# A change to a kernel

A Trainium2 kernel in raw Bass for eight cores. Each change is traced through the code before it is run; then its result is given, and at the end why.

## The inputs

From the reference program:

~~~python
D_MODEL = 1024
BATCH = 16
SEQ = 2048
DEPTH = 1
P_DIM = 256
LRU_WIDTH = 1024
LRU_HEADS = 8
LRU_HEAD_DIM = LRU_WIDTH // LRU_HEADS
CONV_WIDTH = 4
LRU_C = 8.0
POOL_WIDTH = D_MODEL // 2
POOL_WINDOWS = (2, 4, 8, 16)
POOL_GROUPS = len(POOL_WINDOWS)
POOL_GROUP_DIM = POOL_WIDTH // POOL_GROUPS
MAX_WIN = max(POOL_WINDOWS)
IN_COLS = 2 * LRU_WIDTH + 2 * POOL_WIDTH + 2 * D_MODEL
EPS = 1e-6
def setup_inputs(seed: int = 0) -> dict:
    key = jax.random.key(seed)
    ks = jax.random.split(key, 24)
    f32 = jnp.float32
    def nrm(k, shape, fan_in):
        return jax.random.normal(k, shape, f32) * (fan_in ** -0.5)
    x = jax.random.normal(ks[0], (BATCH, SEQ, D_MODEL), f32)
    p = jax.random.normal(ks[1], (DEPTH, BATCH, SEQ, P_DIM), f32)
    norm_g = 1.0 + 0.05 * jax.random.normal(ks[2], (DEPTH, D_MODEL), f32)
    w_in = nrm(ks[3], (DEPTH, D_MODEL, IN_COLS), D_MODEL)
    conv_w = nrm(ks[4], (DEPTH, CONV_WIDTH, LRU_WIDTH), CONV_WIDTH)
    conv_b = 0.02 * jax.random.normal(ks[5], (DEPTH, LRU_WIDTH), f32)
    lru_w_a = nrm(ks[6], (DEPTH, LRU_HEADS, LRU_HEAD_DIM, LRU_HEAD_DIM), LRU_HEAD_DIM)
    lru_b_a = 0.02 * jax.random.normal(ks[7], (DEPTH, LRU_HEADS, LRU_HEAD_DIM), f32)
    lru_w_x = nrm(ks[8], (DEPTH, LRU_HEADS, LRU_HEAD_DIM, LRU_HEAD_DIM), LRU_HEAD_DIM)
    lru_b_x = 0.02 * jax.random.normal(ks[9], (DEPTH, LRU_HEADS, LRU_HEAD_DIM), f32)
    u = jax.random.uniform(ks[10], (DEPTH, LRU_WIDTH), f32, 0.9, 0.999)
    sa = u ** (1.0 / LRU_C)
    lru_lambda = jnp.log(sa) - jnp.log1p(-sa)
    pool_w = nrm(ks[11], (DEPTH, POOL_GROUPS, POOL_GROUP_DIM, POOL_GROUP_DIM), POOL_GROUP_DIM)
    pool_scale = 1.0 + 0.1 * jax.random.normal(ks[12], (DEPTH, POOL_WIDTH), f32)
    w_proj_lru = nrm(ks[13], (DEPTH, LRU_WIDTH, D_MODEL), LRU_WIDTH)
    w_proj_pool = nrm(ks[14], (DEPTH, POOL_WIDTH, D_MODEL), POOL_WIDTH)
    w_out = nrm(ks[15], (DEPTH, D_MODEL, D_MODEL), D_MODEL)
    ple_norm_g = 1.0 + 0.05 * jax.random.normal(ks[16], (DEPTH, D_MODEL), f32)
    w_ple_gate = nrm(ks[17], (DEPTH, D_MODEL, D_MODEL), D_MODEL)
    w_ple_proj = nrm(ks[18], (DEPTH, P_DIM, D_MODEL), P_DIM)
    final_g = 1.0 + 0.05 * jax.random.normal(ks[19], (D_MODEL,), f32)
    return {
        "x": x, "p": p, "norm_g": norm_g, "w_in": w_in,
        "conv_w": conv_w, "conv_b": conv_b,
        "lru_w_a": lru_w_a, "lru_b_a": lru_b_a, "lru_w_x": lru_w_x, "lru_b_x": lru_b_x,
        "lru_lambda": lru_lambda, "pool_w": pool_w, "pool_scale": pool_scale,
        "w_proj_lru": w_proj_lru, "w_proj_pool": w_proj_pool, "w_out": w_out,
        "ple_norm_g": ple_norm_g, "w_ple_gate": w_ple_gate, "w_ple_proj": w_ple_proj,
        "final_g": final_g,
    }
~~~

## The kernel

This version passes the check below. Parts that the changes do not touch are left out, as marked.

~~~python
import numpy as np
from contextlib import ExitStack
import concourse.bass as bass
import concourse.mybir as mybir
from concourse.bass_utils import run_bass_kernel_spmd
F32 = mybir.dt.float32
BF16 = mybir.dt.bfloat16
AF = mybir.ActivationFunctionType
ALU = mybir.AluOpType
NCORES = 8
SEQ = 2048
D = 1024
PD = 256
NSEQ = 2
T = 256
NT = NSEQ * SEQ // T
NQ = 4 * NT
MLAG = 6
GLAG = 2
LAST = NQ + MLAG
U = 128
NU = NSEQ * SEQ // U
EPS = 1e-6
WINS = (2, 4, 8, 16)
NB1, NB2 = 8, 6
XA, GA, XB, GB = 0, 8, 16, 20
CW, CB, BA, BX, LAM, PSC, G1 = 0, 32, 40, 48, 56, 64, 68
NCST = 76
HBA, HBX, HPSC, CH, MH, TMP = 76, 84, 92, 96, 104, 105
def ring1():
    place = {}
    for q in range(LAST):
        names = []
        if q < NQ:
            names.append(("xa", q))
        if 0 <= q - GLAG < NQ:
            names.append(("ga", q - GLAG))
        if 0 <= q - MLAG < NQ:
            names.append(("ma", q - MLAG))
        if q < NQ:
            names.append(("cv", q))
        if 0 <= q - MLAG < NQ:
            names.append(("mb", q - MLAG))
        if q < NQ:
            names.append(("xb", q // 2) if q % 2 == 0 else ("gb", q // 2))
        if q % 2 == 0 and 0 <= q // 2 - 1 < NQ // 2:
            names.append(("pw", q // 2 - 1))
        if q < NQ:
            names += [("r", q), ("i", q)]
        if 0 <= q - MLAG < NQ:
            names += [("pl", q - MLAG), ("pp", q - MLAG)]
        for name in names:
            place[name] = len(place)
    return place
def ring2():
    place = {}
    for t in range(NU + 2):
        if t < NU:
            place["d0", t] = len(place)
            place["d1", t] = len(place)
        if t >= 2:
            for name in ("g0", "e0", "g1", "e1"):
                place[name, t - 2] = len(place)
    return place
def build_program():
# ... lines 66 to 88 left out
    with ExitStack() as st:
        sb = lambda name, shape, dty: st.enter_context(nc.sbuf_tensor(name, shape, dty))
        sem = lambda name: st.enter_context(nc.semaphore(name))
# ... lines 92 to 96 left out
        w_m = sb("w_m_sb", [128, 16, 8, 128], BF16)
        w_pl = sb("w_pl_sb", [128, 8, 8, 128], BF16)
        w_pp = sb("w_pp_sb", [128, 8, 4, 128], BF16)
        hT = [sb("hT%d" % i, [128, 8, T], BF16) for i in range(3)]
        ya = [sb("ya%d" % i, [128, 8, T], BF16) for i in range(2)]
        yb = [sb("yb%d" % i, [128, 4, T], BF16) for i in range(2)]
        tha = sb("tha", [128, 2, T], F32)
        thb = sb("thb", [128, 2, T], F32)
        mT = [sb("mT%d" % i, [128, 2, T], BF16) for i in range(2)]
        with ExitStack() as s1:
            sb1 = lambda name, shape, dty: s1.enter_context(nc.sbuf_tensor(name, shape, dty))
            ps1 = lambda name, shape, dty: s1.enter_context(nc.psum_tensor(name, shape, dty))
            w_f = sb1("w_f_sb", [128, 24, 8, 128], BF16)
            w_a = sb1("w_a_sb", [128, 8, 128], BF16)
            w_x = sb1("w_x_sb", [128, 8, 128], BF16)
            pw = sb1("pw_sb", [128, 4, 128], BF16)
            identf = sb1("identf", [128, 128], F32)
            dg = sb1("dg", [128, 4, 8, 128], BF16)
            rk = sb1("rk", [128, 4, 15], F32)
            xin = sb1("xin", [128, D], F32)
            xT = [sb1("xT%d" % i, [128, 2, T], F32) for i in range(3)]
            rbc = [sb1("rbc%d" % i, [128, T], F32) for i in range(2)]
            xs = [sb1("xs%d" % i, [128, 2, T + 3], BF16) for i in range(3)]
            xcb = [sb1("xcb%d" % i, [128, 2, T], BF16) for i in range(2)]
            bx = [sb1("bx%d" % i, [128, 2, T], F32) for i in range(3)]
            ba = [sb1("ba%d" % i, [128, 2, T], F32) for i in range(3)]
            be = [sb1("be%d" % i, [128, 2, T], F32) for i in range(3)]
            thi = [sb1("thi%d" % i, [128, 2, T], F32) for i in range(2)]
# ... lines 125 to 127 left out
            pb3 = sb1("pb3", [128, 2, T + 15], F32)
            sgb = sb1("sgb", [128, 2, T], F32)
            diffb = sb1("diffb", [128, 2, T], BF16)
            halo_a = sb1("halo_a", [128, NSEQ, 8, 3], BF16)
            halo_b = sb1("halo_b", [128, NSEQ, 4, 15], F32)
            carry = sb1("carry", [128, NSEQ, 8], F32)
            bank1 = [ps1("ps%d" % i, [128, 2, T], F32) for i in range(NB1)]
        with ExitStack() as s2:
            sb2 = lambda name, shape, dty: s2.enter_context(nc.sbuf_tensor(name, shape, dty))
            ps2 = lambda name, shape, dty: s2.enter_context(nc.psum_tensor(name, shape, dty))
# ... lines 138 to 155 left out
        d_wa, d_wx, d_pw = sem("d_wa"), sem("d_wx"), sem("d_pw")
        d_ma, d_mb, d_pl, d_pp = sems("d_ma", 4), sems("d_mb", 4), sems("d_pl", 4), sems("d_pp", 4)
        d_scrw, d_xT, d_rbc, d_m = sem("d_scrw"), sems("d_xT", 3), sems("d_rbc", 2), sems("d_m", 2)
        p_idf, p_rk, p_zero, v_cst, a_sp, v_ch, v_id, v_dg = [sem(n) for n in "p_idf p_rk p_zero v_cst a_sp v_ch v_id v_dg".split()]
        a_ss, p_rs, v_h = sem("a_ss"), sem("p_rs"), sem("v_h")
        p_xs, a_xs, p_ha, a_xc, a_xcb = sem("p_xs"), sem("a_xs"), sem("p_ha"), sem("a_xc"), sem("a_xcb")
        a_thr, a_thi, a_a, a_e2, p_cl, a_sq = [sem(n) for n in "a_thr a_thi a_a a_e2 p_cl a_sq".split()]
        v_xi, v_u, v_sc, p_ca, a_tg, v_tg, v_ya = [sem(n) for n in "v_xi v_u v_sc p_ca a_tg v_tg v_ya".split()]
        p_xb, a_xb, p_hb, v_pl, v_mean, v_df = [sem(n) for n in "p_xb a_xb p_hb v_pl v_mean v_df".split()]
# ... lines 165 to 171 left out
        emptied1 = {}
        for q in range(NQ):
            emptied1["xa", q] = a_xs, q + 1
            emptied1["ga", q] = v_tg, q + 1
            emptied1["cv", q] = a_xc, 2 * q + 2
            emptied1["r", q] = a_thr, 2 * q + 2
            emptied1["i", q] = a_thi, 2 * q + 2
            emptied1["ma", q] = a_tm, 2 * q + 1
# ... lines 180 to 194 left out
        def filled1(e, what, i):
            u = use1[what, i]
            e.wait_ge(full1[u % NB1], u // NB1 + 1)
            return bank1[u % NB1]
        def claim1(e, what, i):
            u = use1[what, i]
            if u >= NB1:
                s, n = emptied1[by_place1[u - NB1]]
                e.wait_ge(s, n)
            return bank1[u % NB1], full1[u % NB1]
        def filled2(e, what, t):
            u = use2[what, t]
            e.wait_ge(full2[u % NB2], u // NB2 + 1)
            return bank2[u % NB2]
        def emptied_by_phase1(e, b):
            s, n = emptied1[by_place1[max(u for u in by_place1 if u % NB1 == b)]]
            e.wait_ge(s, n)
        def claim2(e, what, t):
            u = use2[what, t]
            if u >= NB2:
                s, n = emptied2[by_place2[u - NB2]]
                e.wait_ge(s, n)
            else:
                emptied_by_phase1(e, u)
            return bank2[u % NB2], full2[u % NB2]
        def col(c):
            return cst[:, c:c + 1]
        def flat(t):
            return t[:].rearrange("p c t -> p (c t)")
        def rows2(t):
            j = t // 2
            return j % NSEQ, (j // NSEQ) * T + (t % 2) * U
        with nc.Block() as block:
            @block.sync
            def _(e):
                def load_xin(i):
                    seq, r0 = rows2(i)
                    if i >= 1:
                        e.wait_ge(a_ss, i)
                    e.dma_start(out=xin[:], in_=x_d[seq, r0:r0 + U, :]).then_inc(d_xin, 16)
                def load_xT(k):
                    if k >= 3:
                        e.wait_ge(v_h, 2 * (k - 2))
                    e.dma_start(out=xT[k % 3][:], in_=xT_d[k // 4, :, 2 * (k % 4):2 * (k % 4) + 2, :]).then_inc(d_xT[k % 3], 16)
                def spread_rstd(j):
                    e.wait_ge(p_rs, 2 * j + 2)
                    e.dma_start(out=r_scr[j].rearrange("(h p) -> p h", p=128), in_=stat1[:, 1, j, :],
                                allow_slow_non_contiguous=True).then_inc(d_rst, 16)
                    e.wait_ge(d_rst, 16 * (j + 1))
                    if j >= 2:
                        e.wait_ge(v_h, 8 * (j - 1))
                    e.dma_start(out=rbc[j % 2][:], in_=r_scr[j].partition_broadcast(128)).then_inc(d_rbc[j % 2], 16)
# ... lines 247 to 311 left out
            def _(e):
                def load_f(blk, s):
                    e.dma_start(out=w_f[:, blk:blk + 2], in_=w_in_d[blk:blk + 2].rearrange("b p k n -> p b k n")).then_inc(s, 16)
# ... lines 315 to 328 left out
                def rstd(src, dst, a_sem, a_n, p_sem, i, n):
                    e.wait_ge(a_sem, a_n)
                    e.tensor_scalar(out=dst, in0=src, scalar1=1.0 / D, scalar2=EPS, op0=ALU.mult,
                                    op1=ALU.add).then_inc(p_sem, 1)
                    e.wait_ge(p_sem, 2 * i + 1)
                    e.tensor_tensor(out=dst, in0=dst, in1=col(MH).broadcast_to([128, n]), op=ALU.pow).then_inc(p_sem, 1)
# ... lines 335 to 359 left out
                for g, kw in enumerate(WINS):
                    for pos in range(kw - 1):
                        e.memset(rk[:, g, pos:pos + 1], 1.0 / (pos + 1)).then_inc(p_rk, 1)
                e.memset(pb3[:], 0.0).then_inc(p_zero, 1)
                for q in range(LAST):
                    j, s = q // 4, q % 4
                    seq = j % NSEQ
                    p = q - GLAG
                    if q < NQ:
                        x = xs[q % 3]
                        if q >= 3:
                            filled1(e, "cv", q - 3)
                        if q >= 8:
                            e.wait_ge(p_ha, q - 7)
                        e.tensor_copy(out=x[:, :, 0:3], in_=halo_a[:, seq, 2 * s:2 * s + 2, :]).then_inc(p_xs, 1)
                        e.wait_ge(a_xs, q + 1)
                        e.wait_ge(p_xs, q + 1)
                        e.tensor_copy(out=halo_a[:, seq, 2 * s:2 * s + 2, :], in_=x[:, :, T:T + 3]).then_inc(p_ha, 1)
                    if 0 <= p < NQ:
                        e.wait_ge(v_sc, 2 * p + 2)
                        e.tensor_copy(out=carry[:, (p // 4) % NSEQ, 2 * (p % 4):2 * (p % 4) + 2],
                                      in_=be[p % 3][:, :, T - 1]).then_inc(p_ca, 1)
                    if q < NQ and q % 2 == 0:
                        g = q // 2
                        G = 2 * (g % 2)
# ... lines 385 to 389 left out
                        e.wait_ge(a_xb, g + 1)
                        e.wait_ge(p_xb, g + 1)
                        e.tensor_copy(out=halo_b[:, seq, G:G + 2, :], in_=xbs[:, :, T:T + 15]).then_inc(p_hb, 1)
                    if q < NQ:
                        e.wait_ge(a_e2, q + 1)
                        e.tensor_scalar(out=flat(be[q % 3]), in0=flat(be[q % 3]), scalar1=1.0, scalar2=0.0, op0=ALU.min,
                                        op1=ALU.max).then_inc(p_cl, 1)
                    if s == 0 and j + 1 < NT:
                        rstd(stat1[:, 0, j + 1, :], stat1[:, 1, j + 1, :], a_ss, 2 * j + 4, p_rs, j + 1, 2)
                def load_pT(t):
                    b = t % 3
                    if t >= 3:
                        u = use2["e1", t - 3]
                        e.wait_ge(full2[u % NB2], u // NB2 + 1)
                    e.dma_start(out=pT[b][:], in_=pT_d[t]).then_inc(d_pT[b], 16)
# ... lines 405 to 419 left out
            def _(e):
                def project(what, i, w, blk, src, nk):
                    bank, full = claim1(e, what, i)
                    for c in range(2):
                        for k in range(nk):
                            ins = e.matmul(bank[:, c, :], lhsT=w[:, blk + c, k, :], rhs=src[:, k, :], start=(k == 0),
                                           stop=(k == nk - 1))
                    ins.then_inc(full, 1)
                for q in range(LAST):
                    j, s = q // 4, q % 4
                    p, n = q - GLAG, q - MLAG
                    if q < NQ:
                        if s == 0:
                            e.wait_ge(v_h, 8 * (j + 1))
                        if j == 0:
                            e.wait_ge(d_xa[s], 16)
                        project("xa", q, w_f, XA + 2 * s, hT[j % 3], 8)
                    if 0 <= p < NQ:
                        if p < 4:
                            e.wait_ge(d_ga[p], 16)
                        project("ga", p, w_f, GA + 2 * (p % 4), hT[p // 4 % 3], 8)
                    if 0 <= n < NQ:
                        if n < 4:
                            e.wait_ge(d_ma[n], 16)
                        project("ma", n, w_m, 2 * (n % 4), hT[n // 4 % 3], 8)
                    if q < NQ:
                        bank, full = claim1(e, "cv", q)
                        if q == 0:
                            e.wait_ge(v_dg, 32)
                        e.wait_ge(p_xs, q + 1)
                        e.wait_ge(a_xs, q + 1)
                        for c in range(2):
                            for tap in range(4):
                                ins = e.matmul(bank[:, c, :], lhsT=dg[:, tap, 2 * s + c, :], rhs=xs[q % 3][:, c, tap:tap + T],
                                               start=(tap == 0), stop=(tap == 3))
                        ins.then_inc(full, 1)
                    if 0 <= n < NQ:
                        if n < 4:
                            e.wait_ge(d_mb[n], 16)
                        project("mb", n, w_m, 8 + 2 * (n % 4), hT[n // 4 % 3], 8)
                    if q < NQ and q % 2 == 0:
                        if q < 4:
                            e.wait_ge(d_xb[q // 2], 16)
                        project("xb", q // 2, w_f, XB + 2 * (q // 2 % 2), hT[j % 3], 8)
                    if q < NQ and q % 2 == 1:
                        if q < 4:
                            e.wait_ge(d_gb[q // 2], 16)
                        project("gb", q // 2, w_f, GB + 2 * (q // 2 % 2), hT[j % 3], 8)
                    g = q // 2 - 1
                    if q % 2 == 0 and 0 <= g < NQ // 2:
                        bank, full = claim1(e, "pw", g)
# ... lines 471 to 473 left out
                        for c in range(2):
                            ins = e.matmul(bank[:, c, :], lhsT=pw[:, 2 * (g % 2) + c, :], rhs=diffb[:, c, :], start=True, stop=True)
                        ins.then_inc(full, 1)
                    if q < NQ:
                        e.wait_ge(a_xcb, q + 1)
                        for what, w, d in (("r", w_a, d_wa), ("i", w_x, d_wx)):
                            if q == 0:
                                e.wait_ge(d, 16)
                            bank, full = claim1(e, what, q)
                            for c in range(2):
                                ins = e.matmul(bank[:, c, :], lhsT=w[:, 2 * s + c, :], rhs=xcb[q % 2][:, c, :], start=True,
                                               stop=True)
                            ins.then_inc(full, 1)
                    if 0 <= n < NQ:
                        jm = n // 4
                        if n < 4:
                            e.wait_ge(d_pl[n], 16)
                            e.wait_ge(d_pp[n], 16)
                        if n % 4 == 0:
                            e.wait_ge(v_ya, 4 * jm + 4)
                        project("pl", n, w_pl, 2 * (n % 4), ya[jm % 2], 8)
                        if n % 4 == 0:
# ... lines 496 to 542 left out
            def _(e):
                def square(i):
                    e.wait_ge(d_xin, 16 * (i + 1))
                    e.activation(out=xin[:], in_=xin[:], func=AF.Square,
                                 accum_out=stat1[:, 0, i // 2, i % 2:i % 2 + 1]).then_inc(a_ss, 1)
# ... lines 548 to 555 left out
                for q in range(LAST):
                    j, s = q // 4, q % 4
                    p, n = q - GLAG, q - MLAG
                    if s == 0 and j + 1 < NT:
                        square(2 * j + 2)
                    if q < NQ:
                        if q >= 3:
                            filled1(e, "cv", q - 3)
                            e.wait_ge(p_ha, q - 2)
                        bank = filled1(e, "xa", q)
                        e.activation(out=xs[q % 3][:, :, 3:T + 3], in_=bank[:], func=AF.Copy).then_inc(a_xs, 1)
                    if q % 2 == 0 and q >= 2 and q <= NQ:
                        for i in (q - 2, q - 1):
                            e.wait_ge(p_cl, i + 1)
                            e.activation(out=flat(be[i % 3]), in_=flat(be[i % 3]), func=AF.Sqrt, scale=-1.0,
                                         bias=1.0).then_inc(a_sq, 1)
                    if 0 <= p < NQ:
                        bank = filled1(e, "ga", p)
                        if p >= 2:
                            e.wait_ge(v_ya, p - 1)
                        e.activation(out=thg[p % 2][:], in_=bank[:], func=AF.Tanh, scale=0.5).then_inc(a_tg, 1)
                    if 0 <= n < NQ:
                        bank = filled1(e, "ma", n)
                        if n >= 1:
                            e.wait_ge(v_m, n)
                        e.activation(out=tha[:], in_=bank[:], func=AF.Tanh, scale=0.5).then_inc(a_tm, 1)
                    if q < NQ:
                        bank = filled1(e, "cv", q)
                        if q >= 3:
                            e.wait_ge(v_sc, 2 * (q - 2))
                        for c in range(2):
                            e.activation(out=bx[q % 3][:, c, :], in_=bank[:, c, :], func=AF.Identity,
                                         bias=col(CB + 2 * s + c)).then_inc(a_xc, 1)
                        e.wait_ge(a_xc, 2 * q + 2)
                        if q >= 2:
                            filled1(e, "i", q - 2)
                        e.activation(out=flat(xcb[q % 2]), in_=flat(bx[q % 3]), func=AF.Copy).then_inc(a_xcb, 1)
                    if 0 <= n < NQ:
                        bank = filled1(e, "mb", n)
                        e.activation(out=thb[:], in_=bank[:], func=AF.Tanh, scale=0.5).then_inc(a_tm, 1)
                    if q < NQ and q % 2 == 0:
                        bank = filled1(e, "xb", q // 2)
# ... lines 598 to 601 left out
                    if q < NQ and q % 2 == 1:
                        bank = filled1(e, "gb", q // 2)
                        if q >= 2:
                            e.wait_ge(v_yb, 2 * (q // 2))
                        e.activation(out=sgb[:], in_=bank[:], func=AF.Tanh, scale=0.5).then_inc(a_sg, 1)
                    if q < NQ:
                        bank = filled1(e, "r", q)
                        for c in range(2):
                            e.activation(out=ba[q % 3][:, c, :], in_=bank[:, c, :], func=AF.Tanh, scale=0.5,
                                         bias=col(HBA + 2 * s + c)).then_inc(a_thr, 1)
                        bank = filled1(e, "i", q)
                        if q >= 2:
                            e.wait_ge(v_xi, q - 1)
                        for c in range(2):
                            e.activation(out=thi[q % 2][:, c, :], in_=bank[:, c, :], func=AF.Tanh, scale=0.5,
                                         bias=col(HBX + 2 * s + c)).then_inc(a_thi, 1)
                        e.wait_ge(a_thr, 2 * q + 2)
                        for c in range(2):
                            e.activation(out=ba[q % 3][:, c, :], in_=ba[q % 3][:, c, :], func=AF.Exp,
                                         scale=col(CH + 2 * s + c), bias=col(CH + 2 * s + c)).then_inc(a_a, 1)
                        e.wait_ge(a_a, 2 * q + 2)
                        if q >= 3:
                            e.wait_ge(v_ya, q - 2)
                            e.wait_ge(p_ca, q - 2)
                        e.activation(out=flat(be[q % 3]), in_=flat(ba[q % 3]), func=AF.Square).then_inc(a_e2, 1)
                    if s == 0 and j + 1 < NT:
                        square(2 * j + 3)
                for t in range(NU + 2):
# ... lines 630 to 657 left out
            def _(e):
                def norm(j, i):
                    k = 4 * j + i
                    if i == 0:
                        e.wait_ge(d_rbc[j % 2], 16 * (j // 2 + 1))
                    e.wait_ge(d_xT[k % 3], 16 * (k // 3 + 1))
                    for c in range(2):
                        e.scalar_tensor_tensor(out=hT[j % 3][:, 2 * i + c, :], in0=xT[k % 3][:, c, :],
                                               scalar=col(G1 + 2 * i + c), in1=rbc[j % 2][:], op0=ALU.mult,
                                               op1=ALU.mult).then_inc(v_h, 1)
                e.wait_ge(p_idf, 2)
                e.tensor_copy(out=ident[:], in_=identf[:]).then_inc(v_id, 1)
                e.wait_ge(d_cst, 16)
                e.tensor_scalar(out=cst[:, HBA:HBA + 16], in0=cst[:, BA:BA + 16], scalar1=0.5, scalar2=None,
                                op0=ALU.mult).then_inc(v_cst, 1)
                e.tensor_scalar(out=cst[:, HPSC:HPSC + 4], in0=cst[:, PSC:PSC + 4], scalar1=0.5, scalar2=None,
                                op0=ALU.mult).then_inc(v_cst, 1)
                for tap in range(4):
                    for c in range(8):
                        e.tensor_scalar(out=dg[:, tap, c, :], in0=identf[:], scalar1=col(CW + tap * 8 + c), scalar2=None,
                                        op0=ALU.mult).then_inc(v_dg, 1)
                e.wait_ge(a_sp, 2)
                e.tensor_scalar(out=cst[:, CH:CH + 8], in0=cst[:, TMP:TMP + 8], scalar1=-4.0, scalar2=None,
                                op0=ALU.mult).then_inc(v_ch, 1)
                for i in range(4):
                    norm(0, i)
                e.wait_ge(v_cst, 2)
                for q in range(LAST + 1):
                    n = q - MLAG - 1
                    if 0 <= n < NQ:
# ... lines 688 to 692 left out
                        e.scalar_tensor_tensor(out=thb[:], in0=thb[:], scalar=1.0, in1=bank[:], op0=ALU.add,
                                               op1=ALU.mult).then_inc(v_mb, 1)
                        e.wait_ge(v_ma, n + 1)
                        e.wait_ge(v_mb, n + 1)
                        if n >= 2:
                            e.wait_ge(d_m[n % 2], 16 * (n // 2))
                        e.tensor_tensor(out=mT[n % 2][:], in0=tha[:], in1=thb[:], op=ALU.add).then_inc(v_m, 1)
                    if q % 2 == 1 and q < NQ + 1:
                        g = q // 2
                        G = 2 * (g % 2)
                        first = g // 2 < NSEQ
# ... lines 704 to 711 left out
                        L = T + 15
# ... lines 713 to 743 left out
                    if q % 2 == 1 and 0 <= (q - 3) // 2 < NQ // 2:
                        g = (q - 3) // 2
                        G = 2 * (g % 2)
# ... lines 747 to 753 left out
                    if q % 2 == 0 and 0 <= q // 2 - 1 < NQ // 2:
# ... lines 755 to 757 left out
                        e.scalar_tensor_tensor(out=sgb[:], in0=sgb[:], scalar=1.0, in1=bank[:], op0=ALU.add,
                                               op1=ALU.mult).then_inc(v_sg, 1)
                    jh = (q + 2) // 4
                    if q % 4 in (2, 3) and 1 <= jh < NT:
                        if jh >= 3 and q % 4 == 2:
                            filled1(e, "mb", 4 * (jh - 3) + 3)
                        for i in ((0, 1) if q % 4 == 2 else (2, 3)):
                            norm(jh, i)
                    p = q - GLAG
                    if 0 <= p < NQ:
                        sp, seq = p % 4, (p // 4) % NSEQ
                        e.wait_ge(a_sq, p + 1)
                        e.wait_ge(v_xi, p + 1)
                        e.scalar_tensor_tensor(out=bx[p % 3][:], in0=bx[p % 3][:], scalar=0.5, in1=be[p % 3][:], op0=ALU.mult,
                                               op1=ALU.mult).then_inc(v_u, 1)
                        e.wait_ge(v_u, p + 1)
                        e.wait_ge(a_a, 2 * p + 2)
                        if p >= 8:
                            e.wait_ge(p_ca, p - 7)
                        for c in range(2):
                            e.tensor_tensor_scan(out=be[p % 3][:, c, :], data0=ba[p % 3][:, c, :], data1=bx[p % 3][:, c, :],
                                                 initial=carry[:, seq, 2 * sp + c:2 * sp + c + 1], op0=ALU.mult,
                                                 op1=ALU.add).then_inc(v_sc, 1)
                        bank = bank1[use1["ga", p] % NB1]
                        e.wait_ge(a_tg, p + 1)
                        e.scalar_tensor_tensor(out=thg[p % 2][:], in0=thg[p % 2][:], scalar=1.0, in1=bank[:], op0=ALU.add,
                                               op1=ALU.mult).then_inc(v_tg, 1)
                        e.wait_ge(v_sc, 2 * p + 2)
                        e.wait_ge(v_tg, p + 1)
                        if p >= 8 and sp == 0:
                            filled1(e, "pl", 4 * (p // 4 - 2) + 3)
                        e.scalar_tensor_tensor(out=ya[p // 4 % 2][:, 2 * sp:2 * sp + 2, :], in0=be[p % 3][:], scalar=0.5,
                                               in1=thg[p % 2][:], op0=ALU.mult, op1=ALU.mult).then_inc(v_ya, 1)
                    if q < NQ:
                        e.wait_ge(a_thi, 2 * q + 2)
                        e.wait_ge(a_xcb, q + 1)
                        e.scalar_tensor_tensor(out=bx[q % 3][:], in0=thi[q % 2][:], scalar=1.0, in1=bx[q % 3][:], op0=ALU.add,
                                               op1=ALU.mult).then_inc(v_xi, 1)
                for t in range(NU + 2):
                    if t < NU:
# ... lines 798 to 830 left out
_CACHE = {}
# ... lines 832 to 844 left out
    xa, ga, xb, gb, mab = np.split(w_in, [1024, 2048, 2560, 3072], axis=1)
# ... lines 846 to 867 left out
    return out.astype(np.float32, copy=False)
~~~

## The check

Each version is built for the chip and then run in the instruction-level simulator with its race detector on. The run must end, and the outputs must be finite and agree with the reference within bounds. A version can fail by a data race, a semaphore race, a deadlock, NaN or inf, wrong values, a read of memory that it has not written, or a refusal by the build. The simulator fills memory that was never written with NaN and refuses most reads of bytes that still belong to an earlier tile.

## Change 1, to the kernel above

~~~diff
--- before.py
+++ after.py
@@ -15,8 +15,9 @@
 T = 256
 NT = NSEQ * SEQ // T
 NQ = 4 * NT
-MLAG = 6
-GLAG = 2
+MLAG = 7
+RLAG = 1
+GLAG = 3
 LAST = NQ + MLAG
 U = 128
 NU = NSEQ * SEQ // U
@@ -33,20 +34,18 @@
         names = []
         if q < NQ:
             names.append(("xa", q))
+        if 0 <= q - RLAG < NQ:
+            names += [("r", q - RLAG), ("i", q - RLAG)]
         if 0 <= q - GLAG < NQ:
             names.append(("ga", q - GLAG))
         if 0 <= q - MLAG < NQ:
             names.append(("ma", q - MLAG))
-        if q < NQ:
-            names.append(("cv", q))
         if 0 <= q - MLAG < NQ:
             names.append(("mb", q - MLAG))
         if q < NQ:
             names.append(("xb", q // 2) if q % 2 == 0 else ("gb", q // 2))
         if q % 2 == 0 and 0 <= q // 2 - 1 < NQ // 2:
             names.append(("pw", q // 2 - 1))
-        if q < NQ:
-            names += [("r", q), ("i", q)]
         if 0 <= q - MLAG < NQ:
             names += [("pl", q - MLAG), ("pp", q - MLAG)]
         for name in names:
@@ -97,7 +96,7 @@
         w_m = sb("w_m_sb", [128, 16, 8, 128], BF16)
         w_pl = sb("w_pl_sb", [128, 8, 8, 128], BF16)
         w_pp = sb("w_pp_sb", [128, 8, 4, 128], BF16)
-        hT = [sb("hT%d" % i, [128, 8, T], BF16) for i in range(3)]
+        hT = [sb("hT%d" % i, [128, 8, T], BF16) for i in range(4)]
         ya = [sb("ya%d" % i, [128, 8, T], BF16) for i in range(2)]
         yb = [sb("yb%d" % i, [128, 4, T], BF16) for i in range(2)]
         tha = sb("tha", [128, 2, T], F32)
@@ -111,14 +110,13 @@
             w_x = sb1("w_x_sb", [128, 8, 128], BF16)
             pw = sb1("pw_sb", [128, 4, 128], BF16)
             identf = sb1("identf", [128, 128], F32)
-            dg = sb1("dg", [128, 4, 8, 128], BF16)
             rk = sb1("rk", [128, 4, 15], F32)
             xin = sb1("xin", [128, D], F32)
             xT = [sb1("xT%d" % i, [128, 2, T], F32) for i in range(3)]
             rbc = [sb1("rbc%d" % i, [128, T], F32) for i in range(2)]
-            xs = [sb1("xs%d" % i, [128, 2, T + 3], BF16) for i in range(3)]
+            xs = [sb1("xs%d" % i, [128, 2, T + 3], F32) for i in range(2)]
             xcb = [sb1("xcb%d" % i, [128, 2, T], BF16) for i in range(2)]
-            bx = [sb1("bx%d" % i, [128, 2, T], F32) for i in range(3)]
+            bx = [sb1("bx%d" % i, [128, 2, T], F32) for i in range(4)]
             ba = [sb1("ba%d" % i, [128, 2, T], F32) for i in range(3)]
             be = [sb1("be%d" % i, [128, 2, T], F32) for i in range(3)]
             thi = [sb1("thi%d" % i, [128, 2, T], F32) for i in range(2)]
@@ -128,7 +126,7 @@
             pb3 = sb1("pb3", [128, 2, T + 15], F32)
             sgb = sb1("sgb", [128, 2, T], F32)
             diffb = sb1("diffb", [128, 2, T], BF16)
-            halo_a = sb1("halo_a", [128, NSEQ, 8, 3], BF16)
+            halo_a = sb1("halo_a", [128, NSEQ, 8, 3], F32)
             halo_b = sb1("halo_b", [128, NSEQ, 4, 15], F32)
             carry = sb1("carry", [128, NSEQ, 8], F32)
             bank1 = [ps1("ps%d" % i, [128, 2, T], F32) for i in range(NB1)]
@@ -156,9 +154,9 @@
         d_wa, d_wx, d_pw = sem("d_wa"), sem("d_wx"), sem("d_pw")
         d_ma, d_mb, d_pl, d_pp = sems("d_ma", 4), sems("d_mb", 4), sems("d_pl", 4), sems("d_pp", 4)
         d_scrw, d_xT, d_rbc, d_m = sem("d_scrw"), sems("d_xT", 3), sems("d_rbc", 2), sems("d_m", 2)
-        p_idf, p_rk, p_zero, v_cst, a_sp, v_ch, v_id, v_dg = [sem(n) for n in "p_idf p_rk p_zero v_cst a_sp v_ch v_id v_dg".split()]
+        p_idf, p_rk, p_zero, v_cst, a_sp, v_ch, v_id = [sem(n) for n in "p_idf p_rk p_zero v_cst a_sp v_ch v_id".split()]
         a_ss, p_rs, v_h = sem("a_ss"), sem("p_rs"), sem("v_h")
-        p_xs, a_xs, p_ha, a_xc, a_xcb = sem("p_xs"), sem("a_xs"), sem("p_ha"), sem("a_xc"), sem("a_xcb")
+        p_xs, a_xs, p_ha, v_cv, a_xcb = sem("p_xs"), sem("a_xs"), sem("p_ha"), sem("v_cv"), sem("a_xcb")
         a_thr, a_thi, a_a, a_e2, p_cl, a_sq = [sem(n) for n in "a_thr a_thi a_a a_e2 p_cl a_sq".split()]
         v_xi, v_u, v_sc, p_ca, a_tg, v_tg, v_ya = [sem(n) for n in "v_xi v_u v_sc p_ca a_tg v_tg v_ya".split()]
         p_xb, a_xb, p_hb, v_pl, v_mean, v_df = [sem(n) for n in "p_xb a_xb p_hb v_pl v_mean v_df".split()]
@@ -173,7 +171,6 @@
         for q in range(NQ):
             emptied1["xa", q] = a_xs, q + 1
             emptied1["ga", q] = v_tg, q + 1
-            emptied1["cv", q] = a_xc, 2 * q + 2
             emptied1["r", q] = a_thr, 2 * q + 2
             emptied1["i", q] = a_thi, 2 * q + 2
             emptied1["ma", q] = a_tm, 2 * q + 1
@@ -366,15 +363,20 @@
                     seq = j % NSEQ
                     p = q - GLAG
                     if q < NQ:
-                        x = xs[q % 3]
-                        if q >= 3:
-                            filled1(e, "cv", q - 3)
+                        x = xs[q % 2]
+                        if q >= 2:
+                            e.wait_ge(v_cv, 8 * (q - 1))
                         if q >= 8:
                             e.wait_ge(p_ha, q - 7)
                         e.tensor_copy(out=x[:, :, 0:3], in_=halo_a[:, seq, 2 * s:2 * s + 2, :]).then_inc(p_xs, 1)
                         e.wait_ge(a_xs, q + 1)
                         e.wait_ge(p_xs, q + 1)
                         e.tensor_copy(out=halo_a[:, seq, 2 * s:2 * s + 2, :], in_=x[:, :, T:T + 3]).then_inc(p_ha, 1)
+                    r = q - RLAG
+                    if 0 <= r < NQ:
+                        e.wait_ge(a_e2, r + 1)
+                        e.tensor_scalar(out=flat(be[r % 3]), in0=flat(be[r % 3]), scalar1=1.0, scalar2=0.0, op0=ALU.min,
+                                        op1=ALU.max).then_inc(p_cl, 1)
                     if 0 <= p < NQ:
                         e.wait_ge(v_sc, 2 * p + 2)
                         e.tensor_copy(out=carry[:, (p // 4) % NSEQ, 2 * (p % 4):2 * (p % 4) + 2],
@@ -390,10 +392,6 @@
                         e.wait_ge(a_xb, g + 1)
                         e.wait_ge(p_xb, g + 1)
                         e.tensor_copy(out=halo_b[:, seq, G:G + 2, :], in_=xbs[:, :, T:T + 15]).then_inc(p_hb, 1)
-                    if q < NQ:
-                        e.wait_ge(a_e2, q + 1)
-                        e.tensor_scalar(out=flat(be[q % 3]), in0=flat(be[q % 3]), scalar1=1.0, scalar2=0.0, op0=ALU.min,
-                                        op1=ALU.max).then_inc(p_cl, 1)
                     if s == 0 and j + 1 < NT:
                         rstd(stat1[:, 0, j + 1, :], stat1[:, 1, j + 1, :], a_ss, 2 * j + 4, p_rs, j + 1, 2)
                 def load_pT(t):
@@ -433,38 +431,38 @@
                             e.wait_ge(v_h, 8 * (j + 1))
                         if j == 0:
                             e.wait_ge(d_xa[s], 16)
-                        project("xa", q, w_f, XA + 2 * s, hT[j % 3], 8)
+                        project("xa", q, w_f, XA + 2 * s, hT[j % 4], 8)
+                    r = q - RLAG
+                    if 0 <= r < NQ:
+                        e.wait_ge(a_xcb, r + 1)
+                        for what, w, d in (("r", w_a, d_wa), ("i", w_x, d_wx)):
+                            if r == 0:
+                                e.wait_ge(d, 16)
+                            bank, full = claim1(e, what, r)
+                            for c in range(2):
+                                ins = e.matmul(bank[:, c, :], lhsT=w[:, 2 * (r % 4) + c, :], rhs=xcb[r % 2][:, c, :], start=True,
+                                               stop=True)
+                            ins.then_inc(full, 1)
                     if 0 <= p < NQ:
                         if p < 4:
                             e.wait_ge(d_ga[p], 16)
-                        project("ga", p, w_f, GA + 2 * (p % 4), hT[p // 4 % 3], 8)
+                        project("ga", p, w_f, GA + 2 * (p % 4), hT[p // 4 % 4], 8)
                     if 0 <= n < NQ:
                         if n < 4:
                             e.wait_ge(d_ma[n], 16)
-                        project("ma", n, w_m, 2 * (n % 4), hT[n // 4 % 3], 8)
-                    if q < NQ:
-                        bank, full = claim1(e, "cv", q)
-                        if q == 0:
-                            e.wait_ge(v_dg, 32)
-                        e.wait_ge(p_xs, q + 1)
-                        e.wait_ge(a_xs, q + 1)
-                        for c in range(2):
-                            for tap in range(4):
-                                ins = e.matmul(bank[:, c, :], lhsT=dg[:, tap, 2 * s + c, :], rhs=xs[q % 3][:, c, tap:tap + T],
-                                               start=(tap == 0), stop=(tap == 3))
-                        ins.then_inc(full, 1)
+                        project("ma", n, w_m, 2 * (n % 4), hT[n // 4 % 4], 8)
                     if 0 <= n < NQ:
                         if n < 4:
                             e.wait_ge(d_mb[n], 16)
-                        project("mb", n, w_m, 8 + 2 * (n % 4), hT[n // 4 % 3], 8)
+                        project("mb", n, w_m, 8 + 2 * (n % 4), hT[n // 4 % 4], 8)
                     if q < NQ and q % 2 == 0:
                         if q < 4:
                             e.wait_ge(d_xb[q // 2], 16)
-                        project("xb", q // 2, w_f, XB + 2 * (q // 2 % 2), hT[j % 3], 8)
+                        project("xb", q // 2, w_f, XB + 2 * (q // 2 % 2), hT[j % 4], 8)
                     if q < NQ and q % 2 == 1:
                         if q < 4:
                             e.wait_ge(d_gb[q // 2], 16)
-                        project("gb", q // 2, w_f, GB + 2 * (q // 2 % 2), hT[j % 3], 8)
+                        project("gb", q // 2, w_f, GB + 2 * (q // 2 % 2), hT[j % 4], 8)
                     g = q // 2 - 1
                     if q % 2 == 0 and 0 <= g < NQ // 2:
                         bank, full = claim1(e, "pw", g)
@@ -474,16 +472,6 @@
                         for c in range(2):
                             ins = e.matmul(bank[:, c, :], lhsT=pw[:, 2 * (g % 2) + c, :], rhs=diffb[:, c, :], start=True, stop=True)
                         ins.then_inc(full, 1)
-                    if q < NQ:
-                        e.wait_ge(a_xcb, q + 1)
-                        for what, w, d in (("r", w_a, d_wa), ("i", w_x, d_wx)):
-                            if q == 0:
-                                e.wait_ge(d, 16)
-                            bank, full = claim1(e, what, q)
-                            for c in range(2):
-                                ins = e.matmul(bank[:, c, :], lhsT=w[:, 2 * s + c, :], rhs=xcb[q % 2][:, c, :], start=True,
-                                               stop=True)
-                            ins.then_inc(full, 1)
                     if 0 <= n < NQ:
                         jm = n // 4
                         if n < 4:
@@ -559,16 +547,38 @@
                     if s == 0 and j + 1 < NT:
                         square(2 * j + 2)
                     if q < NQ:
-                        if q >= 3:
-                            filled1(e, "cv", q - 3)
-                            e.wait_ge(p_ha, q - 2)
+                        if q >= 2:
+                            e.wait_ge(v_cv, 8 * (q - 1))
+                            e.wait_ge(p_ha, q - 1)
                         bank = filled1(e, "xa", q)
-                        e.activation(out=xs[q % 3][:, :, 3:T + 3], in_=bank[:], func=AF.Copy).then_inc(a_xs, 1)
-                    if q % 2 == 0 and q >= 2 and q <= NQ:
-                        for i in (q - 2, q - 1):
+                        e.activation(out=xs[q % 2][:, :, 3:T + 3], in_=bank[:], func=AF.Copy).then_inc(a_xs, 1)
+                    if q % 2 == 1 and q >= 3 and q <= NQ + 1:
+                        for i in (q - 3, q - 2):
                             e.wait_ge(p_cl, i + 1)
                             e.activation(out=flat(be[i % 3]), in_=flat(be[i % 3]), func=AF.Sqrt, scale=-1.0,
                                          bias=1.0).then_inc(a_sq, 1)
+                    r = q - RLAG
+                    if 0 <= r < NQ:
+                        sr = r % 4
+                        bank = filled1(e, "r", r)
+                        for c in range(2):
+                            e.activation(out=ba[r % 3][:, c, :], in_=bank[:, c, :], func=AF.Tanh, scale=0.5,
+                                         bias=col(HBA + 2 * sr + c)).then_inc(a_thr, 1)
+                        bank = filled1(e, "i", r)
+                        if r >= 2:
+                            e.wait_ge(v_xi, r - 1)
+                        for c in range(2):
+                            e.activation(out=thi[r % 2][:, c, :], in_=bank[:, c, :], func=AF.Tanh, scale=0.5,
+                                         bias=col(HBX + 2 * sr + c)).then_inc(a_thi, 1)
+                        e.wait_ge(a_thr, 2 * r + 2)
+                        for c in range(2):
+                            e.activation(out=ba[r % 3][:, c, :], in_=ba[r % 3][:, c, :], func=AF.Exp,
+                                         scale=col(CH + 2 * sr + c), bias=col(CH + 2 * sr + c)).then_inc(a_a, 1)
+                        e.wait_ge(a_a, 2 * r + 2)
+                        if r >= 3:
+                            e.wait_ge(v_ya, r - 2)
+                            e.wait_ge(p_ca, r - 2)
+                        e.activation(out=flat(be[r % 3]), in_=flat(ba[r % 3]), func=AF.Square).then_inc(a_e2, 1)
                     if 0 <= p < NQ:
                         bank = filled1(e, "ga", p)
                         if p >= 2:
@@ -579,17 +589,6 @@
                         if n >= 1:
                             e.wait_ge(v_m, n)
                         e.activation(out=tha[:], in_=bank[:], func=AF.Tanh, scale=0.5).then_inc(a_tm, 1)
-                    if q < NQ:
-                        bank = filled1(e, "cv", q)
-                        if q >= 3:
-                            e.wait_ge(v_sc, 2 * (q - 2))
-                        for c in range(2):
-                            e.activation(out=bx[q % 3][:, c, :], in_=bank[:, c, :], func=AF.Identity,
-                                         bias=col(CB + 2 * s + c)).then_inc(a_xc, 1)
-                        e.wait_ge(a_xc, 2 * q + 2)
-                        if q >= 2:
-                            filled1(e, "i", q - 2)
-                        e.activation(out=flat(xcb[q % 2]), in_=flat(bx[q % 3]), func=AF.Copy).then_inc(a_xcb, 1)
                     if 0 <= n < NQ:
                         bank = filled1(e, "mb", n)
                         e.activation(out=thb[:], in_=bank[:], func=AF.Tanh, scale=0.5).then_inc(a_tm, 1)
@@ -605,25 +604,10 @@
                             e.wait_ge(v_yb, 2 * (q // 2))
                         e.activation(out=sgb[:], in_=bank[:], func=AF.Tanh, scale=0.5).then_inc(a_sg, 1)
                     if q < NQ:
-                        bank = filled1(e, "r", q)
-                        for c in range(2):
-                            e.activation(out=ba[q % 3][:, c, :], in_=bank[:, c, :], func=AF.Tanh, scale=0.5,
-                                         bias=col(HBA + 2 * s + c)).then_inc(a_thr, 1)
-                        bank = filled1(e, "i", q)
+                        e.wait_ge(v_cv, 8 * q + 8)
                         if q >= 2:
-                            e.wait_ge(v_xi, q - 1)
-                        for c in range(2):
-                            e.activation(out=thi[q % 2][:, c, :], in_=bank[:, c, :], func=AF.Tanh, scale=0.5,
-                                         bias=col(HBX + 2 * s + c)).then_inc(a_thi, 1)
-                        e.wait_ge(a_thr, 2 * q + 2)
-                        for c in range(2):
-                            e.activation(out=ba[q % 3][:, c, :], in_=ba[q % 3][:, c, :], func=AF.Exp,
-                                         scale=col(CH + 2 * s + c), bias=col(CH + 2 * s + c)).then_inc(a_a, 1)
-                        e.wait_ge(a_a, 2 * q + 2)
-                        if q >= 3:
-                            e.wait_ge(v_ya, q - 2)
-                            e.wait_ge(p_ca, q - 2)
-                        e.activation(out=flat(be[q % 3]), in_=flat(ba[q % 3]), func=AF.Square).then_inc(a_e2, 1)
+                            filled1(e, "i", q - 2)
+                        e.activation(out=flat(xcb[q % 2]), in_=flat(bx[q % 4]), func=AF.Copy).then_inc(a_xcb, 1)
                     if s == 0 and j + 1 < NT:
                         square(2 * j + 3)
                 for t in range(NU + 2):
@@ -662,7 +646,7 @@
                         e.wait_ge(d_rbc[j % 2], 16 * (j // 2 + 1))
                     e.wait_ge(d_xT[k % 3], 16 * (k // 3 + 1))
                     for c in range(2):
-                        e.scalar_tensor_tensor(out=hT[j % 3][:, 2 * i + c, :], in0=xT[k % 3][:, c, :],
+                        e.scalar_tensor_tensor(out=hT[j % 4][:, 2 * i + c, :], in0=xT[k % 3][:, c, :],
                                                scalar=col(G1 + 2 * i + c), in1=rbc[j % 2][:], op0=ALU.mult,
                                                op1=ALU.mult).then_inc(v_h, 1)
                 e.wait_ge(p_idf, 2)
@@ -672,10 +656,6 @@
                                 op0=ALU.mult).then_inc(v_cst, 1)
                 e.tensor_scalar(out=cst[:, HPSC:HPSC + 4], in0=cst[:, PSC:PSC + 4], scalar1=0.5, scalar2=None,
                                 op0=ALU.mult).then_inc(v_cst, 1)
-                for tap in range(4):
-                    for c in range(8):
-                        e.tensor_scalar(out=dg[:, tap, c, :], in0=identf[:], scalar1=col(CW + tap * 8 + c), scalar2=None,
-                                        op0=ALU.mult).then_inc(v_dg, 1)
                 e.wait_ge(a_sp, 2)
                 e.tensor_scalar(out=cst[:, CH:CH + 8], in0=cst[:, TMP:TMP + 8], scalar1=-4.0, scalar2=None,
                                 op0=ALU.mult).then_inc(v_ch, 1)
@@ -697,6 +677,23 @@
                         if n >= 2:
                             e.wait_ge(d_m[n % 2], 16 * (n // 2))
                         e.tensor_tensor(out=mT[n % 2][:], in0=tha[:], in1=thb[:], op=ALU.add).then_inc(v_m, 1)
+                    if q < NQ:
+                        s, x, y = q % 4, xs[q % 2], bx[q % 4]
+                        e.wait_ge(p_xs, q + 1)
+                        e.wait_ge(a_xs, q + 1)
+                        if q == 0:
+                            e.wait_ge(v_cst, 2)
+                        if q >= 4:
+                            e.wait_ge(v_sc, 2 * (q - 4) + 2)
+                        for c in range(2):
+                            e.tensor_scalar(out=y[:, c, :], in0=x[:, c, 0:T], scalar1=col(CW + 2 * s + c),
+                                            scalar2=col(CB + 2 * s + c), op0=ALU.mult, op1=ALU.add).then_inc(v_cv, 1)
+                        for tap in range(1, 4):
+                            for c in range(2):
+                                e.wait_ge(v_cv, 8 * q + 2 * tap + c - 1)
+                                e.scalar_tensor_tensor(out=y[:, c, :], in0=x[:, c, tap:tap + T],
+                                                       scalar=col(CW + tap * 8 + 2 * s + c), in1=y[:, c, :], op0=ALU.mult,
+                                                       op1=ALU.add).then_inc(v_cv, 1)
                     if q % 2 == 1 and q < NQ + 1:
                         g = q // 2
                         G = 2 * (g % 2)
@@ -759,8 +756,8 @@
                                                op1=ALU.mult).then_inc(v_sg, 1)
                     jh = (q + 2) // 4
                     if q % 4 in (2, 3) and 1 <= jh < NT:
-                        if jh >= 3 and q % 4 == 2:
-                            filled1(e, "mb", 4 * (jh - 3) + 3)
+                        if jh >= 4 and q % 4 == 2:
+                            filled1(e, "mb", 4 * (jh - 4) + 3)
                         for i in ((0, 1) if q % 4 == 2 else (2, 3)):
                             norm(jh, i)
                     p = q - GLAG
@@ -768,14 +765,14 @@
                         sp, seq = p % 4, (p // 4) % NSEQ
                         e.wait_ge(a_sq, p + 1)
                         e.wait_ge(v_xi, p + 1)
-                        e.scalar_tensor_tensor(out=bx[p % 3][:], in0=bx[p % 3][:], scalar=0.5, in1=be[p % 3][:], op0=ALU.mult,
+                        e.scalar_tensor_tensor(out=bx[p % 4][:], in0=bx[p % 4][:], scalar=0.5, in1=be[p % 3][:], op0=ALU.mult,
                                                op1=ALU.mult).then_inc(v_u, 1)
                         e.wait_ge(v_u, p + 1)
                         e.wait_ge(a_a, 2 * p + 2)
                         if p >= 8:
                             e.wait_ge(p_ca, p - 7)
                         for c in range(2):
-                            e.tensor_tensor_scan(out=be[p % 3][:, c, :], data0=ba[p % 3][:, c, :], data1=bx[p % 3][:, c, :],
+                            e.tensor_tensor_scan(out=be[p % 3][:, c, :], data0=ba[p % 3][:, c, :], data1=bx[p % 4][:, c, :],
                                                  initial=carry[:, seq, 2 * sp + c:2 * sp + c + 1], op0=ALU.mult,
                                                  op1=ALU.add).then_inc(v_sc, 1)
                         bank = bank1[use1["ga", p] % NB1]
@@ -788,10 +785,11 @@
                             filled1(e, "pl", 4 * (p // 4 - 2) + 3)
                         e.scalar_tensor_tensor(out=ya[p // 4 % 2][:, 2 * sp:2 * sp + 2, :], in0=be[p % 3][:], scalar=0.5,
                                                in1=thg[p % 2][:], op0=ALU.mult, op1=ALU.mult).then_inc(v_ya, 1)
-                    if q < NQ:
-                        e.wait_ge(a_thi, 2 * q + 2)
-                        e.wait_ge(a_xcb, q + 1)
-                        e.scalar_tensor_tensor(out=bx[q % 3][:], in0=thi[q % 2][:], scalar=1.0, in1=bx[q % 3][:], op0=ALU.add,
+                    r = q - RLAG
+                    if 0 <= r < NQ:
+                        e.wait_ge(a_thi, 2 * r + 2)
+                        e.wait_ge(a_xcb, r + 1)
+                        e.scalar_tensor_tensor(out=bx[r % 4][:], in0=thi[r % 2][:], scalar=1.0, in1=bx[r % 4][:], op0=ALU.add,
                                                op1=ALU.mult).then_inc(v_xi, 1)
                 for t in range(NU + 2):
                     if t < NU:
~~~

### Trace

1. Hunks in order.
- Constants: MLAG 7, RLAG 1, GLAG 3, so LAST = 71 with NQ = 64.
- `ring1`: "cv" removed; "r" and "i" move behind "xa" with index q-1.
- Buffers: hT 3 to 4, `dg` removed, `xs` three BF16 to two F32, `bx` 3 to 4, `halo_a` F32. `ba`, `be`, `thi` and `xcb` keep their counts.
- Semaphores: `v_dg` and `a_xc` removed, `v_cv` added; `emptied1["cv"]` removed.
- Pool: the xs guard becomes `v_cv`; the clamp of `be` moves ahead of the carry copy, index r.
- Tensor: conv matmuls removed; r/i matmuls follow "xa"; hT modulo 4.
- Scalar: xs guards, sqrt on odd q, the r/i block moved up with index r, the "cv" block removed, the xcb copy at the end.
- Vector: diagonal build removed, four-tap conv into `bx[q % 4]`, norm guard, scan on `bx[p % 4]`, `v_xi` at index r.

2. Ring against Tensor order. Tensor issues xa, r, i, ga, ma, mb, xb or gb, pw, pl, pp, and `ring1` names them in that order. Uses per trip are 9 (odd q) or 10 (even q) in the steady state. Places and issue order agree.

3. The conv on Vector. At q=0, `wait_ge(v_cst, 2)` and the earlier `wait_ge(d_cst, 16)` cover the CW and CB columns. x is ready through `p_xs` and `a_xs` at q+1. The taps make eight increments per trip: c0 and c1 first (8q+1, 8q+2), then tap 1 c0 waits 8q+1, c1 waits 8q+2, up to tap 3 c1 waiting 8q+6. Each wait names its own previous write, all on one engine. Operands are F32 in SBUF with [128,1] scalars of one dtype, starting at the same partition. Legal, and ordered.

4. Reuse of `xs[q % 2]`. Scalar waits `v_cv` at 8(q-1), which is all of conv q-2, and `p_ha` at q-1, the halo copy of q-2. Pool waits the same `v_cv` before its three columns. For q=2 that is 8 and 1. Closed.

5. Reuse of `bx[q % 4]`. Conv q waits `v_sc` at 2(q-4)+2, so the scan of q-4, the last reader, has finished. At q=4 that is 2; scan 0 runs in Vector trip 3. The Scalar copy waits `v_cv` at 8q+8, and `v_xi` waits `a_xcb`. Closed. `xcb[q % 2]` waits `filled1("i", q - 2)`, whose matmuls follow those of "r". Closed.

6. What waits went with the removed "cv" block on Scalar? It held `if q >= 3: e.wait_ge(v_sc, 2 * (q - 2))`, that is scan q-3 complete. It stood before both the `bx` write and, later in the trip, `ba[q % 3]`. The new conv took the `bx` duty to Vector. Does anything take the `ba` duty? `ba` still has three buffers. The Tanh writing `ba[r % 3]` is preceded, in its block, only by `filled1(e, "r", r)`. The waits `v_ya` at r-2 and `p_ca` at r-2 come after the Exp, just before the `be` square, so they protect `be` only.

7. First candidate: r=3, written by Scalar in trip q=4 to `ba[0]`. The last reader is the scan of p=0, `data0=ba[p % 3][:, c, :]`, in Vector trip 3 (p = q-3). Indirect order must be sought.
- Scalar trip 3 ends with `v_cv` at 32: conv 3, early in Vector trip 3, before the scan.
- Trip 4 begins with `v_cv` at 24 and `p_ha` at 3: earlier still.
- The square in trip 4 waits on `d_xin`. The load's printed wait is `a_ss`; the rest of that queue's order is left out, though its printed Vector waits are on `v_h`, incremented by norms, which precede the scan within a trip.
- Sqrt does not run on even q. Trip 3's sqrt waits `p_cl` for 0 and 1, which the scan itself depends on.
- `v_xi` is waited only before `thi`, after the Tanh of `ba`.

8. Could the bank claims give the order? Places: trip 0: xa0=0, xb0=1; trip 1: xa1=2, r0=3, i0=4, gb0=5; trip 2: xa2=6, r1=7, i1=8, xb1=9, pw0=10; trip 3: xa3=11, r2=12, i2=13, ga0=14, gb1=15; trip 4: xa4=16, r3=17, i3=18. Claim r3 waits for place 9, xb1, and xa4 for place 8, i1, both emptied before trip 3's scan is due. The Tensor wait before r3 is `a_xcb` at 4, which Scalar raises after conv 3. Trip 4's `v_h` wait at 16 is for norms in Vector trip 3, placed before the p block. None follows scan 0.

9. A middle trip, q=22 (even, s=2, so no square), r=21, `ba[0]`; the reader is scan p=18 in Vector trip 21. Trip 21 has xa21, r20, i20, ga18, ma, mb, gb, pl, pp as nine places; relative to xa21=0, r21 is 10 and waits for place 2, i20, emptied by `a_thi`. Only i21, place 11, waits for place 3, ga18 (`v_tg` at 19), and that claim comes after r21's matmuls. The sgb wait `v_yb` at 20 in Scalar trip 21 concerns the yb work, printed ahead of the norms and the scan in Vector trip 21; its exact increments are left out, but they cannot be the scan. So even trips lack the order again.

10. Odd trips: with an even predecessor of ten uses, r is place 11 and waits for place 3, ga(q-4) = ga(r-3), freed by `v_tg`, issued after scan r-3. That may shelter odd q, though it is not a wait on `v_sc`. It does not help q=4 or q=22.

11. Is the overlap real? In Vector trip 3, after conv 3 come pool work, norm(1,2), norm(1,3), `v_u`, then the scan. Scalar needs only conv 3, a copy, Tensor's xa4 and r3, then it overwrites `ba[0]`. The Trainium skill's overview says engines run in parallel and synchronize only through semaphores, and that unsynced access to one memory is a hazard. The write and read are unordered.

12. Remaining places. `be[r % 3]`: the `v_ya` and `p_ca` waits at r-2 cover scan, product and carry of r-3. `thi[r % 2]`: `v_xi` at r-1 covers r-2. hT: norm jh waits for mb of tile jh-4, the last hT reader of that tile on Tensor; fine for four buffers.

13. Deadlock. Vector odd q needs `a_sq` at q-2; Scalar sqrt at q needs clamp q-2, which Pool does in trip q-1 after Scalar's square there, which needs Vector trip q-2. Even q uses the previous trip's sqrt. At the end, q=65 does sqrt 62 and 63, and p=63 runs at q=66 < 71. No cycle. Space: `dg` frees 8 KiB per partition against about 7 KiB added; hT's extra 4 KiB also lasts into the second phase, whose total cannot be formed.

14. Weighing: the build and the run's progress look sound. The fault is Scalar's write of `ba[r % 3]` against Vector's scan of r-3, unordered on even trips from q=4, since the removed `v_sc` wait had no replacement for `ba`. A race detector should report it before any value is compared. The forecast is a data race.

Verdict before the run: it fails with a data race (chance of passing: 7 in 100).

### Result

The version failed with a data race.

~~~text
RaceCondition: Single-core race (core 0)
WRITE(ba0) without proper synchronization with prior op READ(ba0) which is DVE instruction #77, but this WRITE is only synchronized with DVE instructions through #75.
Prior Instruction I-14280 : DVE TensorScalarPtr out=[dt.float32@be0_set:[[512, 128], [1, 256]]] in=[dt.float32@ba0_set:[[512, 128], [1, 256]], dt.float32@carry_set:[[16, 128], [1, 1]], dt.float32@bx0_set:[[512, 128], [1, 256]]] op0=AluOpType.mult reverse0=False op1=AluOpType.add reverse1=False apply_transpose=False is_tensor_scalar_addr=False is_scalar_tensor_tensor=True is_tensor_tensor_scan=True negate_second_output=False  update:S[v_sc]++1
Current Instruction I-11491 : ACT Activation out=[dt.float32@ba0_set:[[512, 128], [1, 256]]] in=[dt.float32@ps1_set:[[512, 128], [1, 256]], dt.float32@cst_set+82:[[120, 128], [1, 1]], 0.5, 0] func=ActivationFunctionType.Tanh  update:S[a_thr]++1
~~~

## Trying a fix

Steps 6 and 7 found it: bank `ps1` is r3's place 17, column 82 is `HBA` plus 6, so the Tanh is r=3, c=0; DVE #77 is scan 0, beyond #75. Scalar must wait for scan r-3 before its first write of `ba[r % 3]`.

~~~diff
--- before.py
+++ after.py
@@ -562,4 +562,6 @@
                         sr = r % 4
                         bank = filled1(e, "r", r)
+                        if r >= 3:
+                            e.wait_ge(v_sc, 2 * (r - 2))
                         for c in range(2):
                             e.activation(out=ba[r % 3][:, c, :], in_=bank[:, c, :], func=AF.Tanh, scale=0.5,
~~~

Scan r-3 raises `v_sc` to 2(r-2), so both halves have been read before Tanh or Exp rewrites `ba`. Vector runs that scan in trip q-1 and needs only Scalar work up to trip q-1, so no cycle appears. Other rotated buffers have their own waits. The remaining risk is the left-out code: the second phase's reuse of shifted memory, which the first race may have hidden. Chance of passing: 85 in 100.

The patched version passed the check.

The run confirms that this one wait removes the reported race and that no deadlock stood behind it; the patched version was not run on a chip. The forecast's "no cycle appears" leaned in part on left-out Vector and Pool lines. The patch cures the fault. It holds Tanh r, and the Scalar work behind it, until scan r-3 is done, and Tanh c=0 also waits for the c=1 scan.

## Why change 1 failed

The deciding rule, from the Trainium skill's architecture page, is that engines run in parallel and synchronize only through semaphores. In the kernel before the change, the Scalar "cv" block held `e.wait_ge(v_sc, 2 * (q - 2))`, which stood ahead of the writes of both `bx` and `ba`; the new conv took over only the `bx` guard. On a chip the scan could read Tanh values instead of the decay; not run.

The trace in hindsight. The forecast before the first run was right. Steps 6 to 8 decided it: the lost `v_sc` wait, the r=3 against p=0 pair, and no order through the bank claims.

Step 11 is false in "Scalar needs only conv 3, a copy, Tensor's xa4 and r3". Trip 4 first runs `square(4)`, waiting for `d_xin` at 80, and r3 sits behind xa4's `v_h` 16, so norm(1,3) must finish too. The window begins after the norms, as step 8 had it.

Steps 7 and 9 leaned on left-out lines for the sync queue and `v_yb`. The result settles that none of the left-out lines orders r=3 after scan 0. The patched version bears out step 13 on deadlock. Step 9's q=22 pair was not reported, so no run tested it alone.

To carry over. When a removed block carried a wait that also guarded a second buffer later in the same engine's trip, list every buffer that wait covered and find, for each, what still orders its first new write after the last read: a wait of its own or a chain of other waits.
